# A change to a kernel

A Trainium2 kernel in raw Bass. Each change is traced through the code before it is run; then its result is given, and at the end why.

## The inputs

From the reference program:

~~~python
D_MODEL = 1024
BATCH = 1
SEQ = 256
DEPTH = 1
CTX_LEN = 256
GRID_W = 64
D_RNN = 1024
RNN_HEADS = 4
RNN_HEAD_DIM = D_RNN // RNN_HEADS
CONV_W = 4
LRU_C = 8.0
D_POOL = 1024
POOL_WINDOWS = (2, 4, 8, 16)
POOL_GROUP = D_POOL // len(POOL_WINDOWS)
IN_COLS = 2 * D_RNN + D_POOL + 2 * D_MODEL
N_EXPERTS = 32
TOP_K = 4
D_FF = 1024
SWIGLU_LIMIT = 7.0
SWIGLU_ALPHA = 1.702
EPS = 1e-6
kernel_name = 'hybrid_rglru_pool_moe_block'
_drawn_inputs = setup_inputs
def setup_inputs(seed: int = 0) -> dict:
    key = jax.random.key(seed)
    ks = iter(jax.random.split(key, 40))
    f32 = jnp.float32
    L = DEPTH
    def nrm(shape, scale):
        return jax.random.normal(next(ks), shape, f32) * scale
    def gain(shape):
        return 1.0 + 0.05 * jax.random.normal(next(ks), shape, f32)
    u = jax.random.uniform(next(ks), (L, 2, D_RNN), f32, minval=0.9, maxval=0.999)
    a0 = u ** (1.0 / LRU_C)
    lam = jnp.log(a0) - jnp.log1p(-a0)
    return {
        'x': nrm((BATCH, SEQ, D_MODEL), 1.0),
        'c': nrm((BATCH, D_MODEL), 1.0),
        'ctx': nrm((BATCH, CTX_LEN, D_MODEL), 1.0),
        'c_ctx': nrm((D_MODEL,), 1.0),
        'w_mod': nrm((L, D_MODEL, 6 * D_MODEL), 0.5 * D_MODEL ** -0.5),
        'b_mod': nrm((L, 6 * D_MODEL), 0.02),
        'norm_pre_mix': gain((L, D_MODEL)),
        'norm_post_mix': gain((L, D_MODEL)),
        'norm_pre_ffn': gain((L, D_MODEL)),
        'norm_post_ffn': gain((L, D_MODEL)),
        'w_in': nrm((L, D_MODEL, IN_COLS), D_MODEL ** -0.5),
        'conv_w': nrm((L, CONV_W, D_RNN), CONV_W ** -0.5),
        'conv_b': nrm((L, D_RNN), 0.02),
        'lru_wa': nrm((L, 2, RNN_HEADS, RNN_HEAD_DIM, RNN_HEAD_DIM), RNN_HEAD_DIM ** -0.5),
        'lru_ba': nrm((L, 2, D_RNN), 0.02),
        'lru_wx': nrm((L, 2, RNN_HEADS, RNN_HEAD_DIM, RNN_HEAD_DIM), RNN_HEAD_DIM ** -0.5),
        'lru_bx': nrm((L, 2, D_RNN), 0.02),
        'lru_lambda': lam,
        'pool_w': nrm((L, len(POOL_WINDOWS), POOL_GROUP, POOL_GROUP), POOL_GROUP ** -0.5),
        'pool_scale': 1.0 + 0.1 * jax.random.normal(next(ks), (L, D_POOL), f32),
        'w_rnn_proj': nrm((L, D_RNN, D_MODEL), D_RNN ** -0.5),
        'w_pool_proj': nrm((L, D_POOL, D_MODEL), D_POOL ** -0.5),
        'w_out': nrm((L, D_MODEL, D_MODEL), D_MODEL ** -0.5),
        'router_w': nrm((L, D_MODEL, N_EXPERTS), D_MODEL ** -0.5),
        'router_b': nrm((L, N_EXPERTS), 0.01),
        'exp_w1': nrm((L, N_EXPERTS, D_MODEL, 2 * D_FF), D_MODEL ** -0.5),
        'exp_b1': nrm((L, N_EXPERTS, 2 * D_FF), 0.02),
        'exp_w2': nrm((L, N_EXPERTS, D_FF, D_MODEL), D_FF ** -0.5),
        'exp_b2': nrm((L, N_EXPERTS, D_MODEL), 0.02),
    }
def setup_inputs(seed=0):
    import zlib
    import numpy as np
    out = dict(_drawn_inputs(seed))
    spreads = {}
    factors = {'norm_post_ffn': 4.13, 'lru_ba': 8.0, 'lru_bx': 8.0, 'exp_b1': 8.0, 'exp_b2': 8.0}
    for name, (base, spread) in spreads.items():
        noise = np.random.default_rng([zlib.crc32(name.encode()), seed]).standard_normal(out[name].shape)
        drawn = base * np.exp(spread * noise) if base else spread * noise
        out[name] = __import__('jax').numpy.asarray(drawn.astype(out[name].dtype))
    for name, factor in factors.items():
        out[name] = (out[name] * factor).astype(out[name].dtype)
    return out
~~~

## The kernel

This version passes the check below. Parts that the changes do not touch are left out, as marked.

~~~python
from contextlib import ExitStack
import numpy as np
# ... lines 3 to 8 stand in the diff
ACT = mybir.ActivationFunctionType
AX = mybir.AxisListType
ds = bass.ds
P = 128
D = 1024
KT = D // P
SEQ = 256
CTX = 256
TOK = CTX + SEQ
TT = SEQ // P
HEADS = 4
ROW = 64
ROWS = SEQ // ROW
PAD = 8
PROW = ROW + 2 * PAD
CONV = 4
E = 32
TOPK = 4
SLOTS = 64
MORE = 16
FILL = (3, 1, 2)
# ... lines 30 to 43 left out
HALF = 512
# ... lines 45 to 68 left out
    plan += [("xr", j, "A") for j in range(4)]
    for s in range(2 * HEADS):
        plan += [("lru", s, None), ("xr", s + 4, "A") if s < 4 else ("xp", s - 4, "A")]
    for kind in ("gg", "mr", "mp"):
        plan += [(kind, c, "A") for c in range(4)]
    plan += [("pw", g, "A") for g in range(4)]
    plan += [("rs", n, "A") for n in range(6)]
    plan += [("pp", c, "V") for c in range(4)]
    plan += [("rp", c, "V") for c in range(4)]
    for t in range(TT):
        plan += [("vt", 2 * t, "A"), ("vt", 2 * t + 1, "A"), ("lg", t, "V"), ("rk", t, "V")]
    return plan
def build(nc, I, out):
    ctx = ExitStack()
    with ctx:
        def sb(name, shape, dt=F32):
            return ctx.enter_context(nc.sbuf_tensor(name, shape, dt))
        def sem(name):
            return ctx.enter_context(nc.semaphore(name))
        arena = sb("arena", [P, NSLOT * CW])
        def slot(n, w=CW):
# ... lines 90 to 95 stand in the diff
        hot = sb("hot", [P, 640])
        b2buf = sb("b2buf", [P, D])
        g2row = sb("g2row", [P, D])
        psum = [ctx.enter_context(nc.psum_tensor(f"bank{b}", [P, BANK], F32)) for b in range(8)]
        ident = sb("ident", [P, P])
        ones = sb("ones", [P, P])
        upper = sb("upper", [P, P])
        slotno = sb("slotno", [P, 512])
        ecol = sb("ecol", [P, 96])
        rcol = sb("rcol", [P, 96])
        jcol = sb("jcol", [P, 1])
        icnt = sb("icnt", [P, 4 * ROW])
        vstage = sb("vstage", [P, 2 * P])
        vecT = sb("vecT", [P, NVEC])
        modT = sb("modT", [P, 32])
        sT = sb("sT", [P, 32 * KT])
        small = sb("small", [P, 160])
# ... lines 113 to 120 stand in the diff
        tabE = sb("tabE", [1, ITEMS], I32)
        tabR = sb("tabR", [1, ITEMS], I32)
        more = sb("more", [1, 1], I32)
        rank = sb("rank", [P, TT * E])
        comb = sb("comb", [P, TT * E])
        xin = arena[:, XC * CW:(XC + 2) * CW].rearrange("p (t d) -> p t d", t=4)
        xc = arena[:, XC * CW:(XC + 2) * CW].rearrange("p (j t) -> p j t", j=KT)
        uT = arena[:, UT * CW:(UT + 2) * CW].rearrange("p (j t) -> p j t", j=KT)
        m1 = temps[:, 0:2048]
        m2 = slot(M2)
        ypT = temps[:, 2048:4096].rearrange("p (j t) -> p j t", j=KT)
        mgT = m1.rearrange("p (j t) -> p j t", j=KT)
        hT = vtokb[:, :].rearrange("p (j t) -> p j t", j=KT)
        gT = x1b[:, :].rearrange("p (j t) -> p j t", j=KT)
        x1 = x1b[:, :].rearrange("p (t d) -> p t d", t=TT)
        vtok = vtokb[:, :].rearrange("p (t d) -> p t d", t=TT)
        mG = temps[:, 2048:4096].rearrange("p (t d) -> p t d", t=TT)
        vT = temps[:, 0:2048].rearrange("p (j t) -> p j t", j=KT)
        scratch = slot(M2, D)
        modrow = [temps[:, g * 256:(g + 1) * 256] for g in range(2)]
        modw = [slot(n).rearrange("p (k n) -> p k n", k=4) for n in MOD_SLOTS]
        iotaI = nc.alloc_sbuf_tensor_at("iotaI", [P, 512], I32, offset=RB_at)
        acc = [slot(ACC), slot(ACC + 1)]
        row = {"g1": slot(ROWS_AT, D), "sc2": arena[:, ROWS_AT * CW + D:(ROWS_AT + 1) * CW], "sh2": b2buf[:, :], "g2": g2row[:, :]}
# ... lines 145 to 157 left out
        brow = {g: arena[:, TMP * CW + n * D:TMP * CW + (n + 1) * D] for n, g in enumerate(("g1", "sh2", "sc2", "g2"))}
        nrow = {g: arena[:, TMP * CW + (n + 4) * D:TMP * CW + (n + 5) * D] for n, g in enumerate(("g1", "sc2", "g2"))}
# ... lines 160 to 174 left out
        inc = RB[0:MORE, 864:896]
        combT = RB[0:E, 896:1152]
        posr = RB[0:MORE, 1152:1248].rearrange("p (r e) -> p r e", r=3)
        exc = RB[0:MORE, 1248:1280]
        look = RB[0:MORE, 192:384].rearrange("p (q n) -> p q n", q=2)
        tabf = RB[0:MORE, 384:386]
        turn = RB[0:MORE, 448:480]
        place = RB[0:MORE, 480:512]
        same = RB[0:MORE, 544:576]
        pick, away, back = (RB[0:MORE, 512 + n:513 + n] for n in range(3))
        ixu = sb("ixu", [P, 16], U32)
        b2s = b2buf[0:E, :]
        rank_v = rank[:, :].rearrange("p (t e) -> p t e", t=TT)
        comb_v = comb[:, :].rearrange("p (t e) -> p t e", t=TT)
        sel = hot[:, 0:128].rearrange("p (t c) -> p t c", t=TT)
        selw = hot[:, 128:384].rearrange("p (t c) -> p t c", t=TT)
        gt = hot[:, 384:640]
        xg = temps[:, 0:512].rearrange("p (h j c) -> p h j c", h=2, j=4)
        xgt = temps[:, 512:1024]
        actT = temps[:, 1024:1536].rearrange("p (h j c) -> p h j c", h=2, j=4)
        yS = temps[:, 1536:2048]
# ... lines 196 to 202 stand in the diff
        tokens_landed = [sem(f"tokens_landed{t}") for t in range(4)]
        xres_landed, b2_landed = sem("xres_landed"), sem("b2_landed")
        w_used = sem("w_used")
        mod_landed = [sem(f"mod_landed{n}") for n in range(8)]
        gm_landed = [sem(f"gm_landed{q}") for q in range(4)]
        mod_used, mod_turned, gm_done, uT_act, uT_dve = (
            sem(n) for n in ("mod_used", "mod_turned", "gm_done", "uT_act", "uT_dve"))
        modrow_ready, coef_read, wo_landed, wo_done = (
            sem(n) for n in ("modrow_ready", "coef_read", "wo_landed", "wo_done"))
        mout_ready = sem("mout_ready")
        cnt_done, cnt_read = sem("cnt_done"), sem("cnt_read")
        ct_done, ct_read = sem("ct_done"), sem("ct_read")
        brow_landed, rows_ready = sem("brow_landed"), sem("rows_ready")
        half_used, half_landed = sem("half_used"), sem("half_landed")
        tail_half = {c: sem(f"tail_half{c}") for c in (3, 5)}
# ... lines 218 to 223 stand in the diff
        consts_ready, pads_ready = sem("consts_ready"), sem("pads_ready")
        job_done = sem("job_done")
        read_act, read_dve = sem("read_act"), sem("read_dve")
        ssq_ready, rstd_var, rstd_root, tok_scaled = sem("ssq_ready"), sem("rstd_var"), sem("rstd_root"), sem("tok_scaled")
        silu_th, silu_ready = sem("silu_th"), sem("silu_ready")
        lam_abs, lam_exp, lru_consts = sem("lam_abs"), sem("lam_exp"), sem("lru_consts")
        mod_ready, rows_used = sem("mod_ready"), sem("rows_used")
        conv_done = sem("conv_done")
        gates_done, gates_read, coef_ready, lru_done = sem("gates_done"), sem("gates_read"), sem("coef_ready"), sem("lru_done")
        gelu_ready, yrnn_ready, pool_ready = sem("gelu_ready"), sem("yrnn_ready"), sem("pool_ready")
        merged_ready = sem("merged_ready")
        ssq2_ready, var2, root2, x1_ready, v_ready, ssq3_ready, var3, root3 = (
            sem(n) for n in ("ssq2_ready", "var2", "root2", "x1_ready", "v_ready", "ssq3_ready", "var3", "root3"))
        neg_max, exps_ready, mask_ready, comb_ready = (
            sem(n) for n in ("neg_max", "exps_ready", "mask_ready", "comb_ready"))
        table_ready, table_done, items_ready = sem("table_ready"), sem("table_done"), sem("items_ready")
        sel_ready, selw_ready, gather_done = sem("sel_ready"), sem("selw_ready"), sem("gather_done")
        glu_ready, sig_ready, act_ready = sem("glu_ready"), sem("sig_ready"), sem("act_ready")
        spread_done, gt_ready, y_ready, scatter_done = (
            sem(n) for n in ("spread_done", "gt_ready", "y_ready", "scatter_done"))
        ssq4_ready, var4, root4, out_ready = sem("ssq4_ready"), sem("var4"), sem("root4"), sem("out_ready")
        act_warm = sem("act_warm")
        act_chain, dve_chain, pool_chain, tail_chain = sem("act_chain"), sem("dve_chain"), sem("pool_chain"), sem("tail_chain")
# ... lines 247 to 265 left out
        w_in, w_mod = I["w_in"][0], I["w_mod"][0]
        chunks, chunk_no = [], {}
        for kind, n, _ in plan:
            c = None
            if kind == "xr" and n < 2:
                c = [(w_in[n * HALF:(n + 1) * HALF, 0:HALF].rearrange("(k p) n -> p k n", p=P), 0)]
            elif kind == "xr" and n >= 4 and n % 2 == 0:
                c = [(cols(w_in, n // 2), 0)]
            elif kind == "lru":
                h, d = n // 2, n % 2
                c = [(I[w][0, d, h].rearrange("(k p) n -> p k n", p=P), q * 512)
# ... lines 277 to 279 left out
            elif kind == "pw" and n == 0:
                c = [(I["pool_w"][0].rearrange("g (k p) n -> p g k n", p=P), 0)]
            elif kind in ("rp", "pp"):
                c = [(cols(I[{"rp": "w_rnn_proj", "pp": "w_pool_proj"}[kind]][0], n), 0)]
# ... lines 284 to 329 left out
        def four_rows(e, c):
            return I["exp_w1"][0, ds(e, 1), c // 2 * 512:(c // 2 + 1) * 512, :].rearrange("a (p r) n -> p (a r) n", r=4)
        def expert_src(e, c):
            if c < 4:
                return I["exp_w1"][0, ds(e, 1), c * 256:(c + 1) * 256, :].rearrange("a (p r) n -> p (a r) n", r=2)
            return I["exp_w2"][0, ds(e, 1), (c - 4) * 512:(c - 3) * 512, :].rearrange("a (p r) n -> p (a r) n", r=4)
        def load_vectors(eng, names):
            for name, n in names:
                src = I[name]
# ... lines 339 to 344 left out
        def xrows(src):
            return src.broadcast_to([P, src.shape[-1]])
        block = ctx.enter_context(nc.Block())
        @block.sync
        def _(sp):
# ... lines 350 to 376 left out
            def load_mod(g):
                for n in range(4):
                    r = slice(n * 256, (n + 1) * 256)
                    for w in range(2):
                        o = w * D + g * HALF
                        sp.dma_start(modw[2 * (2 * g + n // 2) + w][:, n % 2 * 2:n % 2 * 2 + 2, :],
                                     w_mod[r, o:o + HALF].rearrange("(k p) n -> p k n", p=P)).then_inc(mod_landed[4 * g + n], 16)
            for t in range(4):
                src = I["ctx" if t < 2 else "x"][0, t % 2 * P:(t % 2 + 1) * P, :]
                sp.dma_start(xin[:, t, :], src).then_inc(tokens_landed[t], 16)
            load_vectors(sp, (ROWS1 + ROWS2)[1::2])
            for n, parts in enumerate(chunks):
# ... lines 389 to 407 left out
                if n == chunk_no["rp", 0]:
                    sp.wait_ge(job_done, number["rs", 5] + 1)
                    sp.wait_ge(g2_part, 1)
                    for c in range(4):
                        sp.dma_start(wo_w[c], I["w_out"][0, c * 256:(c + 1) * 256, :].rearrange(
# ... lines 413 to 421 left out
            sp.dma_start(x1, I["x"][0].rearrange("(t p) d -> p t d", p=P)).then_inc(xres_landed, 16)
# ... lines 423 to 428 left out
            sp.dma_start(b2s, I["exp_b2"][0]).then_inc(b2_landed, 16)
# ... lines 430 to 447 left out
            with sp.Fori(NP - 1, last_item + 1) as i:
                e = sp.value_load(tabE[0:1, ds(i, 1)], min_val=0, max_val=E - 1)
                for c in range(CPI):
                    sp.wait_ge(w_used, (i - 1) * CPI + (c + 1))
                    load_last(e, c)
            for t in range(TT):
                for half in range(2):
                    r = slice(half * HALF, (half + 1) * HALF)
                    sp.wait_ge(out_ready, 2 * t + half + 1)
                    sp.dma_start(out[0, t * P:(t + 1) * P, r], x1[:, t, r]).then_inc(out_written, 16)
            sp.wait_ge(out_written, 16 * 2 * TT)
        @block.gpsimd
        def _(pool):
            g = nc.gpsimd
            chain = [0]
            def link(ins):
                chain[0] += 1
                ins.then_inc(pool_chain, 1)
                pool.wait_ge(pool_chain, chain[0])
            g.memset(ident[:, :], 0.0)
            g.memset(upper[:, :], 1.0)
            g.memset(sT[:, :], 0.0)
            link(g.memset(ones[:, :], 1.0))
            g.affine_select(out=ident[:, :], in_=ident[:, :], compare_op=ALU.not_equal, fill=1.0, base=0,
# ... lines 472 to 477 stand in the diff
            link(g.tensor_copy(ecol[:, :], iotaI[:, 0:96]))
            link(g.iota(iotaI[:, 0:96], pattern=[[1, 3], [0, 32]], base=1, channel_multiplier=0))
            link(g.tensor_copy(rcol[:, :], iotaI[:, 0:96]))
            link(g.iota(iotaI[:, 0:1], pattern=[[0, 1]], base=1, channel_multiplier=1))
            link(g.tensor_copy(jcol[:, :], iotaI[:, 0:1]))
            g.memset(xrp[:, :, :, 0:2], 0.0)
            g.memset(xrp[:, :, :, CP - 1:CP], 0.0).then_inc(consts_ready, 1)
# ... lines 485 to 494 stand in the diff
                if q in GM_AT[:n]:
                    pool.wait_ge(gm_done, max(m for m in range(n) if GM_AT[m] == q) + 1)
                pool.dma_start(slot(GM_SLOTS[q]), w_mod[k * P:(k + 1) * P, (h + 1) * CW:(h + 2) * CW]).then_inc(gm_landed[q], 16)
            for g_row, c in (("g1", 2), ("sh2", 3), ("sc2", 4), ("g2", 5)):
# ... lines 499 to 508 stand in the diff
                if i + 1 < FETCHED:
                    bias_rows_of(i + 1)
                else:
                    if i + 1 == FETCHED:
                        pool.wait_ge(items_ready, 1)
                    bias_rows_of(pool.value_load(tabE[0:1, i + 1:i + 2], min_val=0, max_val=E - 1))
            last_item = pool.value_load(more[0:1, 0:1], min_val=0, max_val=MORE - 1) + (NP - 1)
            with pool.Fori(FIXED, last_item) as i:
                pool.wait_ge(w_used, i * CPI + 1)
                bias_rows_of(pool.value_load(tabE[0:1, ds(i + 1, 1)], min_val=0, max_val=E - 1))
        @block.tensor
        def _(pe):
            mm = nc.tensor.matmul
            job = [0]
            def start_job(kind, n):
                m = job[0]
                if (kind, n) in TAIL_BANK:
                    if (kind, n) in BANK_AFTER:
                        pe.wait_ge(*read_of(*BANK_AFTER[kind, n]))
                    else:
                        pe.wait_ge(v_ready, 1)
                    return bank_of(kind, n)
                if m >= 4:
                    reader, count = read_at[m - 4]
                    pe.wait_ge(read_act if reader == "A" else read_dve, count)
                return psum[4 + m % 4]
            def end_job(ins):
                job[0] += 1
                ins.then_inc(job_done, 1)
            def arrive(kind, n):
                c = chunk_no[kind, n]
                pe.wait_ge(ring_landed[c % RING], landed[c])
                return chunk_of(kind, n)
            def wo(t, h, k0=0, k1=KT):
                for k in range(k0, k1):
                    last = mm(psum[2 * t + h][:, :], mgT[:, k, t * P:(t + 1) * P],
                              wo_w[k // 2][:, k % 2, h * HALF:(h + 1) * HALF], start=(k == 0), stop=(k == KT - 1))
                if k1 == KT:
                    last.then_inc(wo_done, 1)
            def fill(b, n, w=BANK):
# ... lines 549 to 555 stand in the diff
                bias_products()
# ... lines 557 to 564 stand in the diff
                for k in range(KT):
                    n = 2 * g + k // 4
                    if g == 0 and k == 6:
                        pe.wait_ge(consts_ready, 2)
                        fill(psum[3], 1, 256)
                    pe.wait_ge(mod_landed[4 * g + k // 2], 32)
                    for q in range(2):
                        for w in range(2):
                            c = 32 * (2 * q + w)
                            cols_q = modw[2 * n + w][:, k % 4, :].rearrange("p (j q n) -> p q j n", j=2, q=2)[:, q]
                            last = mm(psum[2 * g][c:c + 32, 0:256], sT[:, 32 * k:32 * k + 32], cols_q,
                                      start=(k == 0), stop=(k == KT - 1))
                    last.then_inc(mod_used, 1)
            def turn_mod(g):
                pe.wait_ge(modrow_ready, g + 1)
                for j in range(2):
                    last = nc.tensor.transpose(psum[2 * g + 1][:, j * P:(j + 1) * P], modrow[g][:, j * P:(j + 1) * P], ident[:, :])
                last.then_inc(mod_turned, 1)
            def xr_rows(j, k):
                pe.wait_ge(uT_act if k % 2 else uT_dve, k // 2 + 1)
                w = chunk_of("xr", k // 4).rearrange("p (k n) -> p k n", k=4)
                return mm(bank_of("xr", j)[:, :], w[:, k % 4, j * P:(j + 1) * P], uT[:, k, :], start=(k == 0), stop=(k == KT - 1))
            pe.wait_ge(consts_ready, 1)
            for kind, n, _ in plan:
                if kind == "lru":
# ... lines 590 to 597 left out
                    for q in range(2):
                        for j in range(2):
                            for k in range(2):
                                last = mm(psum[2 * q + j][:, :], w[:, q, k, j * P:(j + 1) * P],
# ... lines 602 to 635 left out
                if kind == "vec":
                    pe.wait_ge(vecs_landed, 16 * 13)
                    nc.tensor.transpose(b[:, 0:P], vstage[:, 0:P], ident[:, :])
                    end_job(nc.tensor.transpose(b[:, P:P + 64], vstage[0:64, P:2 * P], ident[0:64, 0:64]))
                elif kind == "xt":
                    t, q = n // 2, n % 2
                    for j in range(4):
                        k = 4 * q + j
                        last = nc.tensor.transpose(b[:, j * P:(j + 1) * P], xin[:, t, k * P:(k + 1) * P], ident[:, :])
                    end_job(last)
                elif kind == "xr":
                    w = arrive("xr", n - n % 2).rearrange("p (k n) -> p k n", k=KT)
                    j = n % 2
                    for k in range(KT):
                        last = mm(b[:, :], w[:, k, j * P:(j + 1) * P], uT[:, k, :], start=(k == 0), stop=(k == KT - 1))
                    end_job(last)
                elif kind in ("xp", "gg", "mr", "mp", "rp", "pp"):
                    if kind == "rp" and n == 0:
                        pe.wait_ge(yrnn_ready, 1)
                    if kind == "rp" and n == 3:
                        pe.wait_ge(gates_read, 2 * HEADS)
                        pe.wait_ge(sh2_ready, 1)
                        mm(psum[3][:, 0:E], ones[:, :], sh2sum, start=True, stop=True).then_inc(rb_summed, 1)
# ... lines 659 to 662 left out
                    for j in range(2):
                        for k in range(KT):
                            last = mm(b[:, j * SEQ:(j + 1) * SEQ], w[:, k, j * P:(j + 1) * P], src[:, k, :],
                                      start=(k == 0), stop=(k == KT - 1))
                    end_job(last)
                elif kind == "pw":
# ... lines 669 to 672 left out
                    for j in range(2):
                        for k in range(2):
                            last = mm(b[:, j * SEQ:(j + 1) * SEQ], w[:, n, k, j * P:(j + 1) * P],
                                      xpp[:, n, k * ROWS:(k + 1) * ROWS, PAD:PAD + ROW], start=(k == 0), stop=(k == 1))
                    end_job(last)
                elif kind == "rs":
                    pe.wait_ge(gm_done, 16)
                    end_job(mm(b[:, :], ones[:, :], acc[n // 4][:, n % 4 * HALF:(n % 4 + 1) * HALF], start=True, stop=True))
                elif kind == "vt":
# ... lines 682 to 699 left out
                    for j in range(4):
                        k = 4 * q + j
                        last = nc.tensor.transpose(b[:, j * P:(j + 1) * P], mG[:, t, k * P:(k + 1) * P], ident[:, :])
                    end_job(last)
                elif kind == "lg":
                    if n == 0:
                        wo(1, 1, 2, 6)
                        pe.wait_ge(late_landed, 16 * 6)
                    for k in range(KT):
                        if k % 4 == 0:
                            pe.wait_ge(*read_of("vt", 2 * n + k // 4))
                        last = mm(b[:, 0:E], vT[:, k, n * P:(n + 1) * P], rw[:, k * E:(k + 1) * E],
                                  start=(k == 0), stop=(k == KT - 1))
                    end_job(last)
                elif kind == "rk" and n == 0:
                    wo(1, 1, 6, KT)
                    pe.wait_ge(mask_ready, 1)
                    end_job(mm(b[:, 0:E], upper[:, :], mask[:, 0, :], start=True, stop=True))
                elif kind == "rk":
                    fill(b, FILL[2])
                    mm(b[:, 0:E], ones[:, :], mask[:, 0, :], start=True, stop=False)
                    pe.wait_ge(mask_ready, 2)
                    end_job(mm(b[:, 0:E], upper[:, :], mask[:, 1, :], start=False, stop=True))
                    mm(psum[2][:, 0:E], ones[:, :], mask[:, 0, :], start=True, stop=False)
                    mm(psum[2][:, 0:E], ones[:, :], mask[:, 1, :], start=False, stop=True).then_inc(cnt_done, 1)
            def turn_weights():
                pe.wait_ge(comb_ready, 1)
                pe.wait_ge(*read_of("vt", 2))
                for t in range(TT):
                    last = nc.tensor.transpose(psum[0][0:E, t * P:(t + 1) * P], comb_v[:, t, :], ident[:, :])
                last.then_inc(ct_done, 1)
            def first_gather():
                pe.wait_ge(v_ready, TT)
                pe.wait_ge(sel_ready, 1)
                for q in range(2):
                    r = slice(q * 256, (q + 1) * 256)
                    if q:
                        pe.wait_ge(cnt_read, 1)
                    for t in range(TT):
                        for h in range(2):
                            last = mm(psum[3 - q][h * SLOTS:(h + 1) * SLOTS, r], sel[:, t, :],
                                      vtok[:, t, h * HALF + q * 256:h * HALF + (q + 1) * 256], start=(t == 0), stop=(t == TT - 1))
                    last.then_inc(gather_half, 1)
            def first_turn(q):
# ... lines 744 to 746 left out
                for j in range(2 * q, 2 * q + 2):
                    last = nc.tensor.transpose(psum[1 + 6 * q][:, j * P:(j + 1) * P], xgt[:, q * 256 + j % 2:q * 256 + 256:2], ident[:, :])
                last.then_inc(xT_done, 1)
            def gather(n):
                pe.wait_ge(sel_ready, n + 1)
                b = psum[6]
                for t in range(TT):
                    for h in range(2):
                        last = mm(b[h * SLOTS:(h + 1) * SLOTS, :], sel[:, t, :], vtok[:, t, h * HALF:(h + 1) * HALF],
                                  start=(t == 0), stop=(t == TT - 1))
                last.then_inc(gather_done, 1)
            def turn_tokens(n):
                pe.wait_ge(xgt_ready, n + 2)
                b = psum[4]
                for j in range(4):
                    src = xgt[:, j:HALF:4] if by_four(n) else xgt[:, j // 2 * 256 + j % 2:j // 2 * 256 + 256:2]
                    last = nc.tensor.transpose(b[:, j * P:(j + 1) * P], src, ident[:, :])
# ... lines 764 to 774 left out
            def first_map(i, first=False):
                for c in range(4):
# ... lines 777 to 781 left out
                    for r in range(2):
# ... lines 783 to 786 left out
                        for q in range(2):
                            for h in range(2):
                                o = q * D + h * HALF
                                last = mm(psum[4 + q][h * SLOTS:(h + 1) * SLOTS, :], xg[:, kx // 4, kx % 4, :],
                                          w1_at[s][:, r, o:o + HALF], start=False, stop=(k == KT - 1))
# ... lines 792 to 794 left out
            def second_map(i):
                for c in range(2):
                    s = slot_of(i, 4 + c)
                    arrive_half(i, 4 + c)
                    for r in range(4):
                        if r == 2:
                            arrive_rest(i, 4 + c)
                        for h in range(2):
                            last = mm(psum[6][h * SLOTS:(h + 1) * SLOTS, :], actT[:, c, r, :],
                                      w2_at[s][:, r, h * HALF:(h + 1) * HALF], start=(c == 0 and r == 0), stop=(c == 1 and r == 3))
                    last.then_inc(w_used, 1)
            def second_map_halves(i):
                for q in range(2):
                    for c in range(2):
# ... lines 809 to 811 left out
                        for r in range(4):
                            if q == 0 and r == 2:
                                arrive_rest(i, 4 + c)
                            for h in range(2):
                                o = h * HALF + q * 256
                                last = mm(psum[6 + q][h * SLOTS:(h + 1) * SLOTS, 0:256], actT[:, c, r, :], w2_at[s][:, r, o:o + 256],
                                          start=(c == 0 and r == 0), stop=(c == 1 and r == 3))
                    last.then_inc(y_half, 1)
            def scatter_halves(n):
                pe.wait_ge(gt_ready, n + 1)
                for t in range(TT):
                    for q in range(2):
                        pe.wait_ge(y_ready, n + (1 + q))
                        for h in range(2):
                            r = slice(h * SLOTS, (h + 1) * SLOTS)
                            last = mm(psum[2 * t + h][:, q * 256:(q + 1) * 256], gt[r, t * P:(t + 1) * P], yS[r, q * 256:(q + 1) * 256],
                                      start=False, stop=False, skip_group_check=True)
                    last.then_inc(scatter_done, 1)
            def scatter(n):
                pe.wait_ge(gt_ready, n + 1)
                pe.wait_ge(y_ready, n + 1)
                for t in range(TT):
                    for h in range(2):
                        r = slice(h * SLOTS, (h + 1) * SLOTS)
                        last = mm(psum[2 * t + h][:, :], gt[r, t * P:(t + 1) * P], yS[r, :],
                                  start=False, stop=False, skip_group_check=True)
                    last.then_inc(scatter_done, 1)
            def turn_table():
                pe.wait_ge(table_ready, 1)
                bank_read(7)
                for q in range(2):
                    last = mm(psum[7][0:1, q * MORE:(q + 1) * MORE], tabf[:, q:q + 1], ident[0:MORE, 0:MORE],
                              start=True, stop=True)
                last.then_inc(table_done, 1)
            def sum_g2():
                pe.wait_ge(g2_part, 1)
                for h in range(2):
                    mm(psum[2 + h][:, :], ones[:, :], g2row[:, h * HALF:(h + 1) * HALF], start=True, stop=True).then_inc(g2_summed, 1)
            def bias_rows():
# ... lines 851 to 854 left out
                for t in range(TT):
                    for half in range(2):
                        mm(psum[2 * t + half][:, :], combT[:, t * P:(t + 1) * P], b2s[:, half * 512:(half + 1) * 512],
                           start=True, stop=False, skip_group_check=True)
            def item(i, first=False, last=False):
                pe.wait_ge(bsel_ready, i + 1)
# ... lines 861 to 880 left out
                for j in range(4):
                    turned = nc.tensor.transpose(psum[7][:, j * P:(j + 1) * P], actf[:, j:HALF:4], ident[:, :])
# ... lines 883 to 886 left out
                for t in range(TT):
                    turned = nc.tensor.transpose(psum[5][:, t * P:(t + 1) * P], selw[:, t, :], ident[:, :])
# ... lines 889 to 909 left out
        def _(act):
# ... lines 911 to 913 left out
            def link(ins):
                chain[0] += 1
                ins.then_inc(act_chain, 1)
                act.wait_ge(act_chain, chain[0])
# ... lines 918 to 920 left out
            act.wait_ge(consts_ready, 1)
            a.activation(small[:, 100:102], ones[:, 0:2], ACT.Sqrt)
            for t in range(4):
                act.wait_ge(tokens_landed[t], 16)
                a.activation(temps[:, 2048:3072], xin[:, t, :], ACT.Square, accum_out=stat[:, t:t + 1]).then_inc(ssq_ready, 1)
                act.wait_ge(ssq_ready, t + 1)
                if t % 2:
                    act.wait_ge(rstd_var, t // 2 + 1)
                    a.activation(stat[:, 7 + t:9 + t], stat[:, 3 + t:5 + t], ACT.Sqrt).then_inc(rstd_root, 1)
            a.activation(small[:, 102:104], ones[:, 0:2], ACT.Tanh)
            act.wait_ge(*read_of("vec", 0))
            a.activation(small[:, 0:16], vecT[:, 0:16], ACT.Tanh, scale=0.5).then_inc(silu_th, 1)
            for n in range(4, 8):
                b = job_of("xt", n)
                t, q = n // 2, n % 2
                a.activation(uT[:, 4 * q:4 * q + 4, t * P:(t + 1) * P], b[:, :].rearrange("p (j t) -> p j t", j=4),
                             ACT.Copy).then_inc(read_act, 1)
            act.wait_ge(lam_abs, 1)
            a.activation(lamw[:, 16:32], lamw[:, 0:16], ACT.Exp, scale=-1.0).then_inc(lam_exp, 1)
            for g in range(2):
                act.wait_ge(mod_ready, g + 1)
                act.wait_ge(read_act, read_at[number["xt", 7]][1])
                act.wait_ge(read_dve, read_at[number["xt", 3]][1])
                for k in range(4 * g + 1, 4 * g + 4, 2):
                    for s in range(2):
                        m = 1 - s
                        u = uT[:, k, s * CTX:(s + 1) * CTX]
                        c = 8 * g + 2 * k + m
# ... lines 949 to 955 stand in the diff
            act.wait_ge(consts_ready, 2)
            def take_xr(j):
                b = job_of("xr", j)
                if j >= 2:
                    act.wait_ge(conv_done, j - 1)
                a.activation(xrp[:, j % 2, :, 2:2 + CTX], b[:, :].rearrange("p (s t) -> p s t", s=2),
                             ACT.Copy).then_inc(read_act, 1)
            for j in range(4):
                take_xr(j)
            act.wait_ge(lru_consts, 1)
            for s in range(2 * HEADS):
                h, d = s // 2, s % 2
                act.wait_ge(gates_done, s + 1)
                if s:
                    act.wait_ge(coef_read, s)
                for j in range(2):
                    c = d * KT + 2 * h + j
                    a.activation(thr[:, j, :], psum[j][:, :], ACT.Tanh, bias=lamw[:, 64 + c:65 + c], scale=0.5)
                    ins = a.activation(thi[:, j, :], psum[2 + j][:, :], ACT.Tanh, bias=lamw[:, 80 + c:81 + c], scale=0.5)
                ins.then_inc(gates_read, 1)
                act.wait_ge(gates_read, s + 1)
# ... lines 977 to 981 left out
                                       scale=lamw[:, 112 + c:113 + c])
                link(ins)
                a.activation(rt, tnh, ACT.Sqrt).then_inc(coef_ready, 1)
                if s < 4:
                    take_xr(s + 4)
                else:
                    gi = s - 4
                    b = job_of("xp", gi)
                    if gi == 0:
                        act.wait_ge(pads_ready, 1)
                    ins = a.activation(xpp[:, gi, :, PAD:PAD + ROW], b[:, :].rearrange("p (r q) -> p r q", q=ROW), ACT.Copy)
                    ins.then_inc(read_act, 1)
            for c in range(4):
                b = job_of("gg", c)
                a.activation(x1b[:, c * 512:(c + 1) * 512], b[:, :], ACT.Copy).then_inc(read_act, 1)
            act.wait_ge(read_act, read_at[number["gg", 3]][1])
            a.activation(x1b[:, :], x1b[:, :], ACT.Gelu_apprx_tanh).then_inc(gelu_ready, 1)
            for kind, dst in (("mr", m1), ("mp", m2)):
                if kind == "mp":
                    act.wait_ge(gm_done, GM_EARLY)
                for c in range(4):
                    b = job_of(kind, c)
                    a.activation(dst[:, c * 512:(c + 1) * 512], b[:, :], ACT.Tanh, scale=0.5).then_inc(read_act, 1)
            for gi in range(4):
                b = job_of("pw", gi)
                for j in range(2):
                    c = COL["pool_scale"] + 2 * gi + j
                    ins = a.activation(ypT[:, 2 * gi + j, :], b[:, j * SEQ:(j + 1) * SEQ], ACT.Copy,
                                       scale=vecT[:, c:c + 1])
                ins.then_inc(read_act, 1)
            for n in range(6):
                b = job_of("rs", n)
                r = row[ACC_ROWS[n // 4][n % 4 // 2]]
                a.activation(r[:, n % 2 * HALF:(n % 2 + 1) * HALF], b[:, :], ACT.Copy).then_inc(read_act, 1)
            a.activation(stat[:, 16:18], ones[:, 0:2], ACT.Sqrt).then_inc(act_warm, 1)
            act.wait_ge(act_warm, 1)
            act.wait_ge(rows_ready, 1)
            for kk in range(KT):
                act.dma_start(sh2T[:, kk:kk + 1], row["sh2"][0:1, kk * P:(kk + 1) * P]).then_inc(sh2_turned, 16)
            act.wait_ge(merged_ready, 4)
            def square_mix(t, h):
                act.wait_ge(wo_done, 2 * t + h + 1)
                a.activation(scratch[:, h * HALF:(h + 1) * HALF], psum[2 * t + h][:, :], ACT.Square, scale=0.5,
                             accum_out=small[:, 64 + 2 * t + h:65 + 2 * t + h]).then_inc(ssq2_ready, 1)
                act.wait_ge(ssq2_ready, 2 * t + h + 1)
            def roots(t):
                act.wait_ge(var2, t + 1)
                a.activation(stat[:, 16 + t:17 + t], stat[:, 14 + t:15 + t], ACT.Sqrt).then_inc(root2, 1)
                for h in range(2):
                    n = 2 * t + h
                    act.wait_ge(x1_ready, n + 1)
                    a.activation(scratch[:, h * HALF:(h + 1) * HALF], x1[:, t, h * HALF:(h + 1) * HALF], ACT.Square,
# ... lines 1034 to 1054 left out
            def take_first():
                for q in range(2):
                    r = slice(q * 256, (q + 1) * 256)
# ... lines 1058 to 1070 left out
            def item(i, last=False):
                act.wait_ge(glu_ready, i + 1)
                a.activation(sg, glu, ACT.Sigmoid, scale=ALPHA).then_inc(sig_ready, 1)
                if isinstance(i, int) and i == 0:
                    for h in range(2):
                        act.wait_ge(g2_summed, h + 1)
                        a.activation(g2row[:, h * HALF:(h + 1) * HALF], psum[2 + h][:, :], ACT.Copy).then_inc(g2_ready, 1)
# ... lines 1078 to 1116 left out
        def _(dve):
            v = nc.vector
            chain = [0]
            def link(ins):
                chain[0] += 1
                ins.then_inc(dve_chain, 1)
                dve.wait_ge(dve_chain, chain[0])
# ... lines 1124 to 1132 left out
            for h in range(2):
                dve.wait_ge(ssq_ready, 2 * h + 2)
                v.tensor_scalar(stat[:, 4 + 2 * h:6 + 2 * h], stat[:, 2 * h:2 * h + 2], 1.0 / D, EPS, ALU.mult, ALU.add).then_inc(rstd_var, 1)
# ... lines 1136 to 1152 left out
            dve.wait_ge(consts_ready, 1)
# ... lines 1154 to 1157 left out
            def take_mod(g):
# ... lines 1159 to 1162 left out
                bm = col("b_mod", 0, 16).rearrange("p (w k s) -> p w k s", w=2, s=1)[:, :, 4 * g:4 * g + 4, :].broadcast_to(
# ... lines 1164 to 1167 left out
                gb = col("norm_pre_mix", 4 * g, 4).rearrange("p (k s) -> p k s", s=1).broadcast_to([P, 4, 2])
# ... lines 1169 to 1263 left out
            for gi in range(4):
# ... lines 1265 to 1277 left out
                inv = icnt[:, gi * ROW:(gi + 1) * ROW].rearrange("p (a q) -> p a q", a=1).broadcast_to(
# ... lines 1279 to 1281 left out
                v.tensor_tensor(xs, p[:, :, 8:72], xs, ALU.subtract).then_inc(pool_ready, 1)
# ... lines 1283 to 1289 left out
            v.tensor_tensor(g2row[:, :], acc[1][:, D:2 * D], nrow["g2"], ALU.mult)
# ... lines 1291 to 1299 left out
            for c in range(4):
                r = slice(c * 512, (c + 1) * 512)
# ... lines 1302 to 1306 left out
            dve.wait_ge(late_landed, 16 * 6)
            sh = sh2T[:, :].rearrange("p (k e) -> p k e", e=1).broadcast_to([P, KT, E])
            link(v.tensor_tensor(sh2rw, rw[:, :].rearrange("p (k e) -> p k e", k=KT), sh, ALU.mult))
            v.tensor_reduce(sh2sum, sh2rw.rearrange("p k e -> p e k"), AX.X, ALU.add).then_inc(sh2_ready, 1)
            for c in range(4):
                r = slice(c * 512, (c + 1) * 512)
# ... lines 1313 to 1318 left out
            def one_hot(e, r):
                for t in range(TT):
                    ins = v.tensor_scalar(sel[:, t, :], slotno[:, ds(r * 128, SLOTS)], rank[:, ds(e + t * E, 1)], None,
                                          ALU.is_equal)
                ins.then_inc(sel_ready, 1)
            def weighted(e, r):
                for t in range(TT):
                    ins = v.tensor_scalar(selw[:, t, :], slotno[:, ds(r * 128, 128)], rank[:, ds(e + t * E, 1)],
                                          comb[:, ds(e + t * E, 1)], ALU.is_equal, ALU.mult)
                ins.then_inc(selw_ready, 1)
            ib = ecol[:, 0:E].rearrange("p (k e) -> p k e", k=1).broadcast_to([P, TOPK, E])
            def mix_half(t, h):
                dve.wait_ge(ssq2_ready, 2 * t + h + 1)
                r = slice(h * HALF, (h + 1) * HALF)
                return v.tensor_tensor(mG[:, t, r], psum[2 * t + h][:, :], row["g1"][:, r], ALU.mult)
            def tokens_of(t):
                dve.wait_ge(ssq2_ready, 2 * t + 2)
                link(v.tensor_tensor(stat[:, 12 + t:13 + t], small[:, 64 + 2 * t:65 + 2 * t], small[:, 65 + 2 * t:66 + 2 * t], ALU.add))
                v.tensor_scalar(stat[:, 14 + t:15 + t], stat[:, 12 + t:13 + t], 1.0 / D, EPS, ALU.mult, ALU.add).then_inc(var2, 1)
# ... lines 1338 to 1341 left out
                for h in range(2):
                    r = slice(h * HALF, (h + 1) * HALF)
                    v.scalar_tensor_tensor(x1[:, t, r], mG[:, t, r], stat[:, 18 + t:19 + t], x1[:, t, r],
                                           ALU.mult, ALU.add).then_inc(x1_ready, 1)
                for h in range(2):
                    r = slice(h * HALF, (h + 1) * HALF)
                    dve.wait_ge(x1_ready, 2 * t + h + 1)
                    if h:
# ... lines 1350 to 1352 left out
                        v.tensor_scalar(stat[:, 22 + t:23 + t], stat[:, 20 + t:21 + t], 1.0 / D, EPS, ALU.mult, ALU.add).then_inc(var3, 1)
# ... lines 1354 to 1359 left out
            def route(t):
# ... lines 1361 to 1368 left out
                xb = ixf[:, t, 0:TOPK].rearrange("p (k e) -> p k e", e=1).broadcast_to([P, TOPK, E])
# ... lines 1370 to 1394 left out
            for t in range(TT):
                wb = ew[:, t, :].rearrange("p (k e) -> p k e", e=1).broadcast_to([P, TOPK, E])
# ... lines 1397 to 1402 left out
            for r in range(3):
                ins = v.tensor_scalar(ovr[:, r, :], cnt, float(SLOTS * (r + 1)), None, ALU.is_gt)
# ... lines 1405 to 1420 left out
            link(v.tensor_tensor(exc, inc, ovs, ALU.subtract))
            link(v.tensor_tensor(exc, exc, same, ALU.subtract))
# ... lines 1423 to 1441 left out
            def item(i, last=False):
# ... lines 1443 to 1445 left out
                if not last:
# ... lines 1447 to 1450 left out
                    else:
                        e1 = dve.value_load(tabE[0:1, ds(i + 1, 1)], min_val=0, max_val=E - 1)
                        r1 = dve.value_load(tabR[0:1, ds(i + 1, 1)], min_val=0, max_val=3)
# ... lines 1454 to 1482 left out
            def mout_half(t, half):
# ... lines 1484 to 1487 left out
                r = slice(half * HALF, (half + 1) * HALF)
                return v.tensor_tensor(mout[:, t, r], psum[2 * t + half][:, :], row["g2"][:, r], ALU.mult)
            def variance(t):
                dve.wait_ge(ssq4_ready, 2 * t + 2)
                then(v.tensor_tensor(small[:, 36 + t:37 + t], small[:, 32 + t:33 + t], small[:, 34 + t:35 + t], ALU.add))
                v.tensor_scalar(small[:, 38 + t:39 + t], small[:, 36 + t:37 + t], 1.0 / D, EPS, ALU.mult, ALU.add).then_inc(var4, 1)
            def output(t):
                dve.wait_ge(root4, t + 1)
                then(v.reciprocal(small[:, 42 + t:43 + t], small[:, 40 + t:41 + t]))
                for half in range(2):
                    r = slice(half * HALF, (half + 1) * HALF)
# ... lines 1499 to 1510 left out
_INS = ["x", "c", "ctx", "c_ctx", "w_mod", "b_mod", "norm_pre_mix", "norm_post_mix", "norm_pre_ffn",
        "norm_post_ffn", "w_in", "conv_w", "conv_b", "lru_wa", "lru_ba", "lru_wx", "lru_bx", "lru_lambda",
        "pool_w", "pool_scale", "w_rnn_proj", "w_pool_proj", "w_out", "router_w", "router_b",
        "exp_w1", "exp_b1", "exp_w2", "exp_b2"]
def kernel(**inputs):
# ... lines 1516 to 1523 left out
    out = nc.dram_tensor("out", (1, SEQ, D), F32, kind="ExternalOutput").ap()
# ... lines 1525 to 1527 left out
~~~

## The check

Each version is built for the chip and then run in the instruction-level simulator with its race detector on. The run must end, and the outputs must be finite and agree with the reference within bounds. A version can fail by a data race, a semaphore race, a deadlock, NaN or inf, wrong values, a read of memory that it has not written, or a refusal by the build. The simulator fills memory that was never written with NaN and refuses most reads of bytes that still belong to an earlier tile. The race detector takes semaphore waits and drains, with what follows from them, as order. Queue order serves between TensorE's matmuls and transposes, except in the row-tile case below; on another engine it does not order a compute instruction's write after an earlier compute instruction's read, whatever the distance. It also counts as data races, when nothing orders them, two engines on one PSUM bank and 32-partition quadrant, reads included; two matmuls from different row tiles of one tiling mode into one bank and quadrant; and two Pool instructions in which different Q7 cores both read or both write the same 16 partitions, the cores being counted from each operand's start partition. A wait on an engine's compute instruction covers its earlier compute instructions. Most reads of SBUF or PSUM bytes last written under another tensor's name are refused, padding included.

## Change 1, to the kernel above

~~~diff
--- before.py
+++ after.py
@@ -3,6 +3,7 @@
 import concourse.bass as bass
 from concourse import mybir
 F32 = mybir.dt.float32
+BF16 = mybir.dt.bfloat16
 I32 = mybir.dt.int32
 U32 = mybir.dt.uint32
 ALU = mybir.AluOpType
@@ -90,6 +91,7 @@
             return arena[:, n * CW:n * CW + w]
         vtokb = sb("vtokb", [P, 2048])
         x1b = sb("x1b", [P, 2048])
+        temps_at = -(-nc.sbuf_base // 32) * 32
         temps = sb("temps", [P, 4096])
         RB_at = -(-nc.sbuf_base // 32) * 32
         RB = sb("RB", [P, 1408])
@@ -113,8 +115,9 @@
         lamw = sb("lamw", [P, 8 * 16])
         amod = sb("amod", [P, 2 * KT])
         stat = sb("stat", [P, 32])
-        b1r = sb("b1r", [P, HALF])
-        bsel = sb("bsel", [P, 4 * SLOTS])
+        b1p = sb("b1p", [P, 2 * D], BF16)
+        bsel = sb("bsel", [P, SLOTS], BF16)
+        unit = sb("unit", [P, E], BF16)
         rw = sb("rw", [P, KT * E])
         rb = sb("rb", [P, E])
         sh2T = sb("sh2T", [P, KT])
@@ -196,7 +199,7 @@
         glu, sg, lin, actf = (temps[:, 2048 + q * HALF:2560 + q * HALF] for q in range(4))
         mout = temps[:, 0:2048].rearrange("p (t d) -> p t d", t=TT)
         wo_w = [slot(n).rearrange("p (k n) -> p k n", k=2) for n in OUT_SLOTS]
-        bselq = bsel[:, :].rearrange("p (q c) -> p q c", q=4)
+        b1f = temps[:, 2048:4096]
         ring_landed = [sem(f"ring_landed{r}") for r in range(RING)]
         expert_landed = [sem(f"expert_landed{n}") for n in range(WSLOTS)]
         vecs_landed, late_landed = sem("vecs_landed"), sem("late_landed")
@@ -218,6 +221,7 @@
         g2_part, g2_summed, g2_ready, y_half = (sem(n) for n in ("g2_part", "g2_summed", "g2_ready", "y_half"))
         sh2_turned, sh2_ready, rb_summed, w_ready, gather_half = (
             sem(n) for n in ("sh2_turned", "sh2_ready", "rb_summed", "w_ready", "gather_half"))
+        unit_ready, b1_ready = sem("unit_ready"), sem("b1_ready")
         bsel_ready, xgt_ready, xT_done, xg_ready = sem("bsel_ready"), sem("xgt_ready"), sem("xT_done"), sem("xg_ready")
         actT_done, actT_ready = sem("actT_done"), sem("actT_ready")
         out_written = sem("out_written")
@@ -472,6 +476,9 @@
                             pattern=[[-1, P]], channel_multiplier=1)
             g.affine_select(out=upper[:, :], in_=upper[:, :], compare_op=ALU.is_gt, fill=0.0, base=0,
                             pattern=[[1, P]], channel_multiplier=-1).then_inc(consts_ready, 1)
+            pool.wait_ge(consts_ready, 1)
+            link(g.tensor_tensor(unit[:, :], ident[:, 0:E], ident[:, 2 * E:3 * E], ALU.add))
+            g.tensor_tensor(unit[:, :], unit[:, :], ident[:, 3 * E:4 * E], ALU.add).then_inc(unit_ready, 1)
             link(g.iota(iotaI[:, :], pattern=[[64, 4], [0, 2], [1, 64]], base=1, channel_multiplier=0))
             link(g.tensor_copy(slotno[:, :], iotaI[:, :]))
             link(g.iota(iotaI[:, 0:96], pattern=[[0, 3], [1, 32]], base=0, channel_multiplier=0))
@@ -485,10 +492,17 @@
             xz = xpp[:, :, :, :].rearrange("p g r q -> p (g r) q")
             g.memset(xz[:, :, 0:PAD], 0.0)
             g.memset(xz[:, :, PAD + ROW:PROW], 0.0).then_inc(pads_ready, 1)
+            def split_bias():
+                pool.wait_ge(late_landed, 16 * 6)
+                link(g.tensor_copy(b1p[:, :], b1f))
+                link(g.tensor_tensor(b1f[64:P, :], b1f[64:P, :], b1p[64:P, :], ALU.subtract))
+                link(g.tensor_copy(b1p[64:P, :], b1f[64:P, :]))
+                g.tensor_tensor(b1p[96:P, :], b1f[96:P, :], b1p[96:P, :], ALU.subtract).then_inc(b1_ready, 1)
             pool.wait_ge(mod_used, 2 * KT)
             for n in range(16):
                 k, h, q = n // 2, n % 2, GM_AT[n]
                 if n == GM_EARLY:
+                    split_bias()
                     pool.wait_ge(lru_done, 2 * HEADS)
                 if n >= GM_EARLY:
                     pool.wait_ge(job_done, number["gg", 0] + 1 + (n - GM_EARLY))
@@ -499,10 +513,10 @@
                 pool.dma_start(brow[g_row], xrows(I["b_mod"][0:1, c * D:(c + 1) * D])).then_inc(brow_landed, 16)
             for g_row, name in (("g1", "norm_post_mix"), ("sc2", "norm_pre_ffn"), ("g2", "norm_post_ffn")):
                 pool.dma_start(nrow[g_row], xrows(I[name])).then_inc(brow_landed, 16)
-            unit = ident[:, :].rearrange("p (q e) -> p e q", q=4)
             def bias_rows_of(e):
-                one = unit[:, ds(e, 1), :].rearrange("p a q -> p q a").broadcast_to([P, 4, SLOTS])
-                g.tensor_copy(bselq, one).then_inc(bsel_ready, 1)
+                g.tensor_copy(bsel[:, :], unit[:, ds(e, 1)].broadcast_to([P, SLOTS])).then_inc(bsel_ready, 1)
+            pool.wait_ge(unit_ready, 1)
+            pool.wait_ge(b1_ready, 1)
             bias_rows_of(0)
             for i in range(FIXED):
                 pool.wait_ge(w_used, i * CPI + 1)
@@ -549,7 +563,7 @@
                 for _ in range(n):
                     mm(b[:, 0:w], ones[:, :], slotno[:, 0:w], start=True, stop=True)
             def first_bias():
-                pe.wait_ge(late_landed, 16 * 6)
+                pe.wait_ge(b1_ready, 1)
                 pe.wait_ge(bsel_ready, 1)
                 pe.wait_ge(*read_of("vt", 0))
                 bank_read(4)
@@ -557,8 +571,8 @@
             def bias_products():
                 for q in range(4):
                     h = q % 2
-                    r = slice(q * E, (q + 1) * E)
-                    mm(psum[4 + q // 2][h * SLOTS:(h + 1) * SLOTS, :], bselq[r, q, :], b1r[r, :], start=True, stop=False)
+                    mm(psum[4 + q // 2][h * SLOTS:(h + 1) * SLOTS, :], bsel[:, :], b1p[:, q * HALF:(q + 1) * HALF],
+                       start=True, stop=False)
             def bank_read(b):
                 pe.wait_ge(*read_of(*max((key for key in number if bank_of(*key) is psum[b]), key=lambda key: number[key])))
             def mod_columns(g):
@@ -949,7 +963,7 @@
                         ins = a.activation(u, u, ACT.Identity, bias=modT[:, c:c + 1], scale=amod[:, 2 * k + m:2 * k + m + 1])
                     ins.then_inc(uT_act, 1)
             for q in range(4):
-                act.dma_start(b1r[q * E:(q + 1) * E, :], I["exp_b1"][0][:, q * HALF:(q + 1) * HALF]).then_inc(late_landed, 16)
+                act.dma_start(b1f[q * E:(q + 1) * E, :], I["exp_b1"][0]).then_inc(late_landed, 16)
             act.dma_start(rw[:, :].rearrange("p (k e) -> p k e", k=KT),
                           I["router_w"][0].rearrange("(k p) e -> p k e", p=P)).then_inc(late_landed, 16)
             act.dma_start(rb[:, :], I["router_b"].broadcast_to([P, E])).then_inc(late_landed, 16)
~~~

### Trace

1. The diff, in order.
   - `BF16` is added.
   - `temps_at` is computed from `nc.sbuf_base`.
   - `b1r` [P,512] F32 and `bsel` [P,256] F32 become `b1p` [P,2048] BF16, `bsel` [P,64] BF16 and `unit` [P,32] BF16.
   - `bselq` goes and `b1f = temps[:, 2048:4096]` comes.
   - Semaphores `unit_ready` and `b1_ready` are added.
   - Pool builds `unit` after the `upper` select.
   - Pool gains `split_bias()`, called at `n == GM_EARLY`.
   - `bias_rows_of` copies one broadcast column, behind two new waits.
   - `first_bias` waits on `b1_ready` instead of `late_landed`.
   - `bias_products` uses K = 128 with bf16 operands into banks 4 and 5.
   - The four ACT bias DMAs now write `b1f`.

2. Space: `b1r` and `bsel` took 2048 + 1024 = 3072 B per partition. The new three take 4096 + 128 + 64 = 4288 B, so growth is 1216 B. `NSLOT` and `CW` are not printed, so the total cannot be formed. `temps_at` has no printed reader.

3. Is `ident` complete when `unit` reads it? Its affine select precedes the `upper` select, which does `.then_inc(consts_ready, 1)`. Pool then does `pool.wait_ge(consts_ready, 1)`, and a wait on a compute instruction covers earlier compute instructions of that engine. The second increment of `consts_ready` comes later from Pool itself, so no other increment can meet that wait. The first add is linked and the second carries `unit_ready`. For e = 5, column 5 of `unit` has ones in rows 5, 69 and 101. Row 37 is absent, because columns 32:64 of `ident` are not added. Ones are exact in bf16.

4. Does the split reproduce fp32? The DMAs put [32,2048] of `exp_b1` in rows 0:32, 32:64, 64:96 and 96:128 of `b1f`, and the shapes match.
   - Copy: every row of `b1p` is hi.
   - Subtract on 64:P: `b1f` is the residual r1.
   - Copy on 64:P: `b1p` is mid.
   - Subtract on 96:P: `b1p` rows 96:128 are r1 − mid, which is lo.
   
   For e = 5 the product sums hi (row 5), mid (row 69) and lo (row 101). Three bf16 parts carry about 24 bits, so the value holds.

5. Is the product legal and aligned with the old bank layout? For q = 0..3, the banks are 4, 4, 5, 5 and the output partitions are 0, 64, 0, 64. `b1p[:, q*512:(q+1)*512]` is one full bank of columns. Both operands are bf16 and the output is fp32 PSUM. The later matmuls in `first_map` use `start=False`; `start=True` clears only the written quadrants, so halves 0:64 and 64:128 do not disturb each other. The old row tiles at 32q are gone, which leaves no row-tile conflict in this group.

6. Pool cores: an operand that starts at partition 64 or 96 maps partitions to other Q7 cores than one starting at 0, so consecutive Pool instructions need waits. The Trainium skill's GPSIMD page says consecutive Pool instructions are not a barrier between the cores. The first three split instructions go through `link`, and each waits on its own increment. The fourth increments `b1_ready`, and `pool.wait_ge(b1_ready, 1)` stands before `bias_rows_of(0)`, the next printed compute. That gap is covered. The preceding pad memsets start at partition 0, as the first split copy does.

7. Can the new waits lock? `split_bias` waits for `late_landed` at 96. The six ACT DMAs (four bias, `rw`, `rb`) give 6 × 16 = 96, so only the full sum meets it. ACT issues them after its `uT` work, which waits for `mod_ready`; the printed part of that path does not need Pool's late `GM` loads. `unit_ready` and `b1_ready` are raised once each. On PE, `first_bias` waits for 1. The rewrite of `bsel` still follows `pool.wait_ge(w_used, i * CPI + 1)`, after the bias products of item i. No cycle shows.

8. Does `b1f` get its bytes safely? ACT's Square writes `temps[:, 2048:3072]`, and ACT waits for each: `act.wait_ge(ssq_ready, t + 1)`, t = 3 giving 4. The DMAs are issued afterwards, so this early reuse is ordered. `modrow` is in `temps[:, 0:512]`, disjoint. The definitions of the LRU work tiles (`thr`, `thi`, `rt`) are left out; nothing is concluded from them. Every printed access to these bytes goes through the name `temps`.

9. Who next overwrites the staging bytes after Pool? `ypT = temps[:, 2048:4096]`, written by ACT in the `pw` loop: gi = 0 writes columns 2048:2560, gi = 1 columns 2560:3072, and gi = 3 ends at 4096. Pool reads and writes the same columns in `split_bias`. Before the change, no printed access by Pool used them, so no such order was needed. What orders Pool's last access before ACT's first write?
   - ACT waits for `gm_done` at `GM_EARLY` before `mp`. Those chunks are n = 0 .. GM_EARLY − 1, whose loads Pool issues before it calls `split_bias`. The wait therefore says nothing about the split.
   - ACT's `job_of("pw", 0)` rests on PE's job. That job reads `xpp` and the pool weights; DVE's `pool_ready` stands behind `xpp`. PE's wait lines in that branch are left out.
   - `pe.wait_ge(gm_done, 16)` would cover the first three split instructions, since Pool waits for each of them and chunks from `GM_EARLY` on are loaded after them. It sits in the `rs` branch, and the plan puts all four `pw` jobs before `rs`.
   - `b1_ready` is awaited only by Pool and by PE in `first_bias`. `first_bias` waits for `read_of("vt", 0)`, which comes after `pw` in the plan.
   - `late_landed` shows that the DMA landed, not that Pool has read.

10. Could another path exist? Only through waits in lines left out. The DVE lines around the pooling loop are partly left out. The printed `wait_ge(job_done, number["gg", 0] + 1 + ...)` runs from PE to Pool, the wrong direction. Pool's `lru_done` wait comes after the split and only holds Pool back. If Pool is slow over its four wide operations, PE and ACT may run on through `gg`, `mr` and `mp` by the printed waits.

11. Which effect comes first? `ypT` values overwriting an unsplit `b1f` would spoil the bias, and a late Pool subtract on partitions 64:128 would spoil `ypT`. In a usual schedule the split may finish long before `pw`, so values may stay right, but the detector counts the missing order itself.

12. Weighing: arithmetic, selectors, PSUM groups, Pool core order and wait totals close. The open place is `temps[:, 2048:4096]` between Pool's `split_bias` and ACT's `ypT` write. The printed waits give no order there, and only left-out lines could supply one. The forecast is a data race on those bytes, with a pass as the alternative if left-out lines give the order.

Verdict before the run: it fails with a data race (chance of passing: 45 in 100).

### Result

The version failed with a data race.

~~~text
RaceCondition: Single-core race (core 0)
WRITE(temps) without proper synchronization with prior op READ(temps) which is Pool instruction #36, but this WRITE is only synchronized with Pool instructions through #25.
Prior Instruction I-1448 :  PL TensorTensor wait:S[pool_chain]>=13 out=[dt.bfloat16@b1p_set+196608:[[2048, 32], [1, 2048]]] in=[dt.float32@temps_set+395264:[[4096, 32], [1, 2048]], dt.bfloat16@b1p_set+196608:[[2048, 32], [1, 2048]]] op=AluOpType.subtract  update:S[b1_ready]++1
Current Instruction I-6060 : ACT Activation wait:S[job_done]>=34 out=[dt.float32@temps_set+2048:[[4096, 128], [1, 256]]] in=[dt.float32@bank5_set:[[512, 128], [1, 256]], 0, dt.float32@vecT_set+184:[[192, 128], [1, 1]], 0] func=ActivationFunctionType.Copy 
~~~

## Trying a fix

Step 9 found it: ACT I-6060, the first `ypT` write, waits only for `job_done` at 34 and covers Pool through #25, while Pool #36 (I-1448, `split_bias`'s last subtract, raising `b1_ready`) reads `temps`. ACT must await `b1_ready` before its `pw` loop.

~~~diff
--- before.py
+++ after.py
@@ -1017,4 +1017,5 @@
                     b = job_of(kind, c)
                     a.activation(dst[:, c * 512:(c + 1) * 512], b[:, :], ACT.Tanh, scale=0.5).then_inc(read_act, 1)
+            act.wait_ge(b1_ready, 1)
             for gi in range(4):
                 b = job_of("pw", gi)
~~~

`b1_ready` is raised once, by the split's last instruction, so the wait covers all four split instructions before any `ypT` column is written. The split needs `late_landed` at 96, from DMAs that ACT issued long before, and ACT's earlier `gm_done` wait already requires the loads ahead of the split. No cycle shows. The remaining risk is a later fault that this race hid, such as the accuracy of the bf16 bias or another left-out use of `temps`. Chance of passing: 88 in 100.

The patched version passed the check.

The run confirms the order through `b1_ready`; the patched version was not run on a chip. The try's finding of no cycle rested partly on left-out lines; the patched run, which ended, bears it out. The try's "must" is too strict: a wait on `b1_ready` by PE before its first `pw` job would also give the order, since ACT waits for that job (not run). The patch cures the fault: ACT now waits for the split's last access before its first `ypT` write. Each split instruction spans all the staging columns, so a wait at a later `gi` would not do. It gives up only running the `pw` copies beside an unfinished split, which was the race itself, and keeps the whole change.

## Why change 1 failed

The deciding rule, from the check, is that a write after another engine's read needs a path of semaphore waits or drains. Before the change no printed Pool access touched these columns, so none was needed.

The Trainium skill's architecture page says engines run in parallel and unsynced access to the same memory is a real hazard. On a chip a slow split could read `ypT` values as bias residuals, or its earlier subtract on partitions 64 to 127 could write over `ypT` (not run).

The trace in hindsight. The forecast was right. Step 9 decided it: it named `ypT`'s write over the staging columns and went through `gm_done`, `job_of("pw", 0)`, `b1_ready` and `late_landed` without finding an order.

Steps 9 and 10 left one path open because lines of PE's `pw` branch and of DVE's pooling loop are left out; the message settles it. Step 9's cover by `gm_done` at 16 leaves out the last subtract: no printed Pool wait on `b1_ready` stands between it and the loads issued after it. Step 8's doubt about the LRU tiles is not named by the message, and the patched version passes without a change there. Step 7's finding of no cycle agrees with the patched version, which keeps those waits and adds one on ACT.

To carry over. When a change stages data in a shared scratch buffer and has a new engine process it there, list the next writer of those columns and find a path of waits or drains, direct or through other engines, from that engine's last access to that write; a wait on the load, or on work issued before the processing, does not serve.
